# A change to a kernel

A Trainium2 kernel in raw Bass. Each change is traced through the code before it is run; then its result is given, and at the end why.

## The inputs

From the reference program:

~~~python
D_MODEL = 2048
BATCH = 1
SEQ = 256
DEPTH = 1
N_HEADS = 16
HEAD_DIM = 128
D_ATTN = N_HEADS * HEAD_DIM
MOBA_BLOCK = 256
MOBA_TOPK = 3
Q_CHUNK = 16
ROPE_THETA = 500000.0
ROT_DIM = HEAD_DIM // 4
D_RNN = 2048
N_RNN_BLOCKS = 16
RNN_BLOCK = D_RNN // N_RNN_BLOCKS
CONV_WIDTH = 4
LRU_C = 8.0
MEM_LEN = 256
MEM_HEADS = 4
MEM_HEAD_DIM = 128
D_MEM = MEM_HEADS * MEM_HEAD_DIM
D_FF = -(-8 * D_MODEL // (3 * 256)) * 256
IN_WIDTH = 2 * D_RNN + 3 * D_ATTN + 2 * D_MODEL
RMS_EPS = 1e-6
NEG_INF = -1e30
kernel_name = "hawk_moba_gated_hybrid"
_drawn_inputs = setup_inputs
def setup_inputs(seed: int = 0) -> dict:
    key = jax.random.key(seed)
    ks = jax.random.split(key, 32)
    f32 = jnp.float32
    def nrm(k, shape, fan_in):
        return jax.random.normal(k, shape, f32) * (fan_in ** -0.5)
    def gain(k, shape):
        return 1.0 + 0.02 * jax.random.normal(k, shape, f32)
    def bias(k, shape):
        return 0.01 * jax.random.normal(k, shape, f32)
    L = DEPTH
    x = jax.random.normal(ks[0], (BATCH, SEQ, D_MODEL), f32)
    mem = jax.random.normal(ks[1], (BATCH, MEM_LEN, D_MODEL), f32)
    offset = jax.random.randint(ks[2], (BATCH, 1), 0, 1024, dtype=jnp.int32)
    positions = (offset + jnp.arange(SEQ, dtype=jnp.int32)[None, :]).astype(jnp.int32)
    a_init = jax.random.uniform(ks[3], (L, D_RNN), f32, 0.9, 0.999)
    lru_lambda = jnp.log(a_init) - jnp.log1p(-a_init)
    return {
        "x": x,
        "mem": mem,
        "positions": positions,
        "norm_mix_g": gain(ks[4], (L, D_MODEL)),
        "w_in": nrm(ks[5], (L, D_MODEL, IN_WIDTH), D_MODEL),
        "conv_w": nrm(ks[6], (L, CONV_WIDTH, D_RNN), CONV_WIDTH),
        "conv_b": bias(ks[7], (L, D_RNN)),
        "lru_w_a": nrm(ks[8], (L, N_RNN_BLOCKS, RNN_BLOCK, RNN_BLOCK), RNN_BLOCK),
        "lru_b_a": bias(ks[9], (L, D_RNN)),
        "lru_w_i": nrm(ks[10], (L, N_RNN_BLOCKS, RNN_BLOCK, RNN_BLOCK), RNN_BLOCK),
        "lru_b_i": bias(ks[11], (L, D_RNN)),
        "lru_lambda": lru_lambda,
        "w_rnn_proj": nrm(ks[12], (L, D_RNN, D_MODEL), D_RNN),
        "w_attn_proj": nrm(ks[13], (L, D_ATTN, D_MODEL), D_ATTN),
        "w_mix_out": nrm(ks[14], (L, D_MODEL, D_MODEL), D_MODEL),
        "norm_xq_g": gain(ks[15], (L, D_MODEL)),
        "norm_mem_g": gain(ks[16], (L, D_MODEL)),
        "w_xq": nrm(ks[17], (L, D_MODEL, D_MEM), D_MODEL),
        "w_xkv": nrm(ks[18], (L, D_MODEL, 2 * D_MEM), D_MODEL),
        "w_xo": nrm(ks[19], (L, D_MEM, D_MODEL), D_MEM),
        "norm_ffn_g": gain(ks[20], (L, D_MODEL)),
        "w_ffn_gate": nrm(ks[21], (L, D_MODEL, D_FF), D_MODEL),
        "w_ffn_up": nrm(ks[22], (L, D_MODEL, D_FF), D_MODEL),
        "w_ffn_down": nrm(ks[23], (L, D_FF, D_MODEL), D_FF),
        "norm_final_g": gain(ks[24], (D_MODEL,)),
    }
def setup_inputs(seed=0):
    import zlib
    import numpy as np
    out = dict(_drawn_inputs(seed))
    spreads = {}
    factors = {'norm_mix_g': 7.397,
     'conv_b': 7.219,
     'lru_b_a': 8.0,
     'lru_b_i': 8.0,
     'norm_xq_g': 8.0,
     'norm_mem_g': 8.0,
     'norm_ffn_g': 16.387,
     'norm_final_g': 8.076}
    for name, (base, spread) in spreads.items():
        noise = np.random.default_rng([zlib.crc32(name.encode()), seed]).standard_normal(out[name].shape)
        drawn = base * np.exp(spread * noise) if base else spread * noise
        out[name] = __import__('jax').numpy.asarray(drawn.astype(out[name].dtype))
    for name, factor in factors.items():
        out[name] = (out[name] * factor).astype(out[name].dtype)
    return out
~~~

## The kernel

This version passes the check below. Parts that the changes do not touch are left out, as marked.

~~~python
import numpy as np
import concourse.bass as bass
from concourse import mybir
from contextlib import ExitStack
F32 = mybir.dt.float32
F32R = mybir.dt.float32r
I32 = mybir.dt.int32
ALU = mybir.AluOpType
ACT = mybir.ActivationFunctionType
AX = mybir.AxisListType.X
P = 128
SEQ, D, F, MEM = 256, 2048, 5632, 256
TT = SEQ // P
GW = 512
KG = D // GW
NB = GW // P
KT = D // P
R = 4
LEAD = R
CK = 2
CG = KT // CK
WARM_UP = 4
EPS = 1e-6
ATT_SCALE = float(P) ** -0.5
FA, FB = 6, 5
ROT = 16
IN_COLS = {"xr": 0, "yr": D, "q": 2 * D, "k": 3 * D, "v": 4 * D, "g_rnn": 5 * D, "g_attn": 6 * D}
GELU_C = 0.7978845608028654
TWO_PI = 6.283185307179586
MAGIC = 12582912.0
PI_PARTS = [6.25, 0.03125, 0.0019340515136718750]
PI_PARTS.append(TWO_PI - sum(PI_PARTS))
GROUPS = []
for _j in range(KG):
    GROUPS += [("g_rnn", _j, KT), ("xr", _j, KT), ("yr", _j, KT)]
GROUPS += [("k", 0, KT)]
GROUPS += [("rnn_out", _j, KT) for _j in range(KG)]
GROUPS += [("q", 0, KT), ("v", 0, KT), ("g_attn", 0, KT)]
for _j in range(1, KG):
    GROUPS += [("k", _j, KT), ("q", _j, KT), ("v", _j, KT), ("g_attn", _j, KT)]
GROUPS += [("attn_out", _j, KT) for _j in range(KG)]
GROUPS += [("mix", _j, KT) for _j in range(KG)]
GROUPS += [("mem_k", 0, KT), ("mem_q", 0, KT), ("mem_v", 0, KT)]
GROUPS += [("cross_out", _j, NB) for _j in range(KG)]
UP_PLAN = "O0 O1 W3 O2 O4 W5 O6 O7".split()
PLAIN_UP = [f"O{_kp}" for _kp in range(CG)]
DOWN_PLAN = {("a", 0): "O0 O1 O3 O5 W2 O6 O7 W4 O8 O9 O10 O11".split(),
             ("a", 2): "O0 O1 W2 O3 O5 W4 O7 O8 W6 O9 O10 O11".split(),
             ("b", 0): "O0 O1 O3 O5 W2 O6 W4 O7 O8 O9".split()}
X_SUMS = [int(_step[1:]) for _step in UP_PLAN if _step[0] == "W"]
F_SUMS = {_part: sorted({int(_step[1:]) for (_of, _j), _plan in DOWN_PLAN.items() if _of == _part for _step in _plan if _step[0] == "W"})
          for _part in ("a", "b")}
N0, GI, END, KIND, STEPS = {}, {}, {}, {}, {}
_n = _g = 0
for _stage, _j, _tiles in GROUPS:
    N0[_stage, _j], GI[_stage, _j], END[_stage, _j] = _n, _g, _n + _tiles // CK
    _n, _g = _n + _tiles // CK, _g + 1
def steps_of(plan):
    steps = []
    for step in plan:
        kp = int(step[1:])
        steps += [("O", kp, 0), ("O", kp, 1)] if step[0] == "O" else [("A", kp, 0), ("B", kp, 1), ("C", kp, None), ("D", kp, None)]
    return steps
PLACED = []
for _part, _groups in (("a", FA), ("b", FB)):
    for _j in range(_groups):
        PLACED.append((("gate_" + _part, _j), ("up_" + _part, _j), PLAIN_UP if (_part, _j) == ("a", 0) else UP_PLAN))
    for _j in range(0, KG if _part == "a" else KG // 2, 2):
        PLACED.append((("down_" + _part, _j), ("down_" + _part, _j + 1), DOWN_PLAN[_part, _j]))
    if _part == "b":
        PLACED += [(("down_b", _j), None, None) for _j in range(KG // 2, KG)]
for _first, _second, _plan in PLACED:
    if _second is None:
        N0[_first], GI[_first], END[_first] = _n, _g, _n + FB * NB // CK
        _n, _g = _n + FB * NB // CK, _g + 1
        continue
    STEPS[_first] = steps_of(_plan)
    for _c, (_kind, _kp, _half) in enumerate(STEPS[_first]):
        KIND[_n + _c] = _kind
    N0[_first], GI[_first], GI[_second] = _n, _g, _g + 1
    _n, _g = _n + len(STEPS[_first]), _g + 2
    END[_first], END[_second] = _n - 1, _n
CHUNKS = _n
LOADED = [_n for _n in range(CHUNKS) if KIND.get(_n) not in ("C", "D")]
LOAD_OF = {_n: _load for _load, _n in enumerate(LOADED)}
SUMMED = {_kind: sorted(_n for _n in KIND if KIND[_n] == _kind) for _kind in "CD"}
SUM_OF = {_n: _w + 1 for _kind in "CD" for _w, _n in enumerate(SUMMED[_kind])}
FIRST_SUM = {_first: next((_kp for _kind, _kp, _ in _steps if _kind == "A"), None) for _first, _steps in STEPS.items()}
def last_sum(first):
    kinds = [kind for kind, _, _ in STEPS[first]]
    return len(kinds) - 1 - kinds[::-1].index("D") if "D" in kinds else None
LAST_HALVES = [slice(D - GW, D - GW // 2), slice(D - GW // 2, D)]
OUT_PARTS = [slice(0, GW), slice(GW, D - GW), slice(D - GW, D)]
CW, CB, BA, BI, LAM = 0, 4, 5, 6, 7
def build(nc, dram):
    ctx = ExitStack()
    with ctx:
        sems = {}
        def sem(name):
            if name not in sems:
                sems[name] = ctx.enter_context(nc.semaphore(name))
            return sems[name]
        K1 = 1024
        total = 207 * K1
        ctx.enter_context(nc.sbuf_tensor("arena", [P, total], mybir.dt.uint8))
        arena = nc.sbuf_base - total
        top = [0]
        def region(size):
            top[0] += size
            assert top[0] <= total
            return arena + top[0] - size
        def at(name, offset, shape, dt=F32):
            return nc.alloc_sbuf_tensor_at(name, [P] + shape, dt, offset=offset)
        def new(name, shape, dt=F32):
            size = 4 * int(np.prod(shape))
            return at(name, region((size + 31) // 32 * 32), shape, dt)
        raw = new("w_raw", [R, CK, GW])
        whi = new("w_hi", [R, CK, GW], F32R)
        wlo = new("w_lo", [R, CK, GW], F32R)
        xhi = new("x_hi", [KT, SEQ], F32R)
        xlo = new("x_lo", [KT, SEQ], F32R)
        U, V, G, S = region(32 * K1), region(32 * K1), region(16 * K1), region(16 * K1)
        vhi, vlo = at("v_hi", V, [KT, SEQ], F32R), at("v_lo", V + 16 * K1, [KT, SEQ], F32R)
        inner_hi = at("inner_hi", U, [FA * NB, SEQ], F32R)
        inner_lo = at("inner_lo", V, [FA * NB, SEQ], F32R)
        mhi, mlo = at("merged_hi", U, [KT, SEQ], F32R), at("merged_lo", U + 16 * K1, [KT, SEQ], F32R)
        rtok = at("rnn_tok", U, [TT, GW])
        conv = at("conv_T", U + 4 * K1, [NB, SEQ])
# ... lines 129 to 156 left out
        STAGE = [region(4 * K1), region(4 * K1)]
# ... lines 158 to 160 left out
        LW = region(8 * K1)
# ... lines 162 to 165 left out
        PAD = region(4 * NB * (4 + SEQ))
# ... lines 167 to 195 left out
        gps = [ctx.enter_context(nc.psum_tensor(f"group{p}", [P, TT, GW], F32)) for p in range(2)]
        side = [ctx.enter_context(nc.psum_tensor(f"side{p}", [P, NB, SEQ], F32)) for p in range(2)]
# ... lines 198 to 203 left out
        START = 1
        def slot_of(n):
            return n % R, n // R
        def raw_of(n):
            return LOAD_OF[n] % R, LOAD_OF[n] // R
        def buf_of(g):
            return g % 2, g // 2
        def wait_product(engine, end):
            s, used = slot_of(end - 1)
            engine.wait_ge(w_used[s], START + used + 1)
        def wait_taken(engine, g):
            p, before = buf_of(g)
            engine.wait_ge(taken[p], START + before + 1)
        block = ctx.enter_context(nc.Block())
        @block.sync
        def _(sync):
            def load(n, w, row, col):
                s, _ = raw_of(n)
                if LOAD_OF[n] >= R:
                    earlier, used = slot_of(LOADED[LOAD_OF[n] - R])
                    sync.wait_ge(w_ready[earlier], START + used + 1)
                sync.dma_start(raw[:, s], w[row:row + CK * P, col:col + GW].rearrange("(k p) n -> p k n", p=P)).then_inc(raw_full[s], 16)
            def group(n, w, col, rows_=KT, row0=0):
                for c in range(rows_ // CK):
                    load(n + c, w, row0 + c * CK * P, col)
            def pair(first, ws, row0, cols):
                for c, (_, kp, half) in enumerate(STEPS[first]):
                    if half is not None:
                        load(N0[first] + c, ws[half], row0 + kp * CK * P, cols[half])
            def x_pair(c):
                sync.dma_start(xT_in[:, c * CK:(c + 1) * CK, :], dram["x_T"][:, c * CK:(c + 1) * CK, :]).then_inc(sem(f"xT_loaded{c}"), 16)
            w_in = dram["w_in"]
            def in_group(name, j):
                group(N0[name, j], w_in, IN_COLS[name] + j * GW)
# ... lines 238 to 269 left out
            for part, f0, groups in (("a", 0, FA), ("b", FA, FB)):
                for j in range(groups):
                    pair(("gate_" + part, j), (dram["w_ffn_gate"], dram["w_ffn_up"]), 0, ((f0 + j) * GW,) * 2)
                for q in range(0, KG if part == "a" else KG // 2, 2):
                    pair(("down_" + part, q), (dram["w_ffn_down"],) * 2, f0 * GW, (q * GW, (q + 1) * GW))
            for q in range(KG // 2, KG):
# ... lines 276 to 282 left out
        def _(pool):
            G_ = nc.gpsimd
# ... lines 285 to 288 left out
            def then(inst):
                chain[0] += 1
                inst.then_inc(sem("pool_chain"), 1)
                pool.wait_ge(sem("pool_chain"), chain[0])
            def root_of(name):
                pool.wait_ge(sem("var_" + name), 1)
                G_.tensor_tensor(rstd[name][:, :], var[name][:, :], pw[:, :], ALU.pow).then_inc(sem("rstd_" + name), 1)
            def rstd_of_mean(name, value):
                pool.wait_ge(sem(name + "_mean"), value)
                then(G_.tensor_scalar(var[name][:, :], ss[name][:, :], EPS, None, ALU.add))
                then(G_.tensor_tensor(rstd[name][:, :], var[name][:, :], pw[:, :], ALU.pow))
                G_.tensor_scalar(hrstd[name][:, :], rstd[name][:, :], 0.5, None, ALU.mult).then_inc(sem("rstd_" + name), 1)
            def block_params(j):
                if j >= 2:
                    pool.wait_ge(sem("rnn_lo"), j - 1)
                G_.tensor_copy(pj[j % 2][:, 0:BA + 1, :], params[:, 0:BA + 1, j * NB:(j + 1) * NB])
                for row, src in ((BI, half_bi), (LAM, neg_sp4)):
                    last = G_.tensor_copy(pj[j % 2][:, row, :], src[:, j * NB:(j + 1) * NB])
                last.then_inc(sem("pj_ready"), 1)
# ... lines 308 to 340 left out
        def _(pe):
            for signal in w_used:
                pe.sem_inc(signal, START)
            def products(out, h, l, s, k, start, stop):
                nc.tensor.matmul(out, h, whi[:, s, k, :], start=start, stop=False)
                nc.tensor.matmul(out, h, wlo[:, s, k, :], start=False, stop=False)
                return nc.tensor.matmul(out, l, whi[:, s, k, :], start=False, stop=stop)
# ... lines 348 to 362 left out
            def pair_of(first, xh, xl, sh, sl, sums):
# ... lines 364 to 366 left out
                for c, (kind, kp, half) in enumerate(steps):
# ... lines 368 to 373 left out
                    if kind == "O":
                        p = (p0, p1)[half]
                        for k in range(CK):
                            for tt, tok in enumerate((tok0, tok1)):
                                last = products(gps[p][:, tt, :], xh[:, k0 + k, tok], xl[:, k0 + k, tok], s, k,
                                                c < 2 and k == 0, c >= len(steps) - 2 and k == CK - 1)
                    else:
                        w = sums.index(kp)
                        begin, end = kp == order[0], kp == order[-1]
# ... lines 383 to 394 left out
            def transpose(src, dst, done):
                for k in range(NB):
                    for tt in range(TT):
                        last = nc.tensor.transpose(dst[:, k, tt * P:(tt + 1) * P], src[:, tt, k * P:(k + 1) * P], ident)
                last.then_inc(sem(done), 1)
            def yr_T(j):
                wait_taken(pe, GI["yr", j])
                pe.wait_ge(sem("r_z"), j + 1)
                transpose(rtok, side[0], "yr_T")
# ... lines 404 to 421 left out
            for j in range(KG):
                if j == 0:
                    first_chunk()
                for c in gemm_of("g_rnn", j, xhi, xlo, first=1 if j == 0 else 0):
                    if j == 0:
                        pe.wait_ge(sem("x_lo"), c + 2)
# ... lines 428 to 453 left out
            for j in range(KG):
                for c in gemm_of("rnn_out", j, vhi, vlo):
                    if j == 0 and c in (0, 6):
                        pe.wait_ge(sem("rnn_lo"), KG - 1 if c == 0 else KG)
            for j in range(KG):
                if j > 0:
# ... lines 460 to 495 left out
            def merge_T(j):
                pe.wait_ge(sem("merged"), j + 1)
                transpose(stage[j % 2], side[j % 2], "merged_T")
            def res_T(name, g, j):
                wait_taken(pe, g)
                transpose(xres[:, :, j * GW:(j + 1) * GW], side[j % 2], name + "_T")
            for j in range(KG):
                for c in gemm_of("attn_out", j, vhi, vlo):
                    if j == 0 and c in (0, 6):
                        pe.wait_ge(sem("attn_lo"), KG - 1 if c == 0 else KG)
                    if c == 2 and j >= 1:
                        merge_T(j - 1)
            for j in range(KG):
                for c in gemm_of("mix", j, mhi, mlo):
                    if c == 2:
                        if j == 0:
                            merge_T(KG - 1)
                        else:
                            res_T("x1", GI["mix", j - 1], j - 1)
                    if c == 6 and j == 0:
                        pe.wait_ge(sem("merged_lo"), KG)
            pe.wait_ge(sem("mem_lo"), KG - 1)
            for c in gemm_of("mem_k", 0, vhi, vlo):
                if c == 6:
                    pe.wait_ge(sem("mem_lo"), KG)
                if c == 2:
                    res_T("x1", GI["mix", KG - 1], KG - 1)
            pe.wait_ge(sem("x1_lo"), KG)
            for c in gemm_of("mem_q", 0, xhi, xlo):
                if c == 2:
                    wait_taken(pe, GI["mem_k", 0])
                    transpose(ktok, side[0], "ck_T_ps")
            for c in gemm_of("mem_v", 0, vhi, vlo):
                if c == 1:
                    wait_taken(pe, GI["mem_q", 0])
                    transpose(qtok, side[1], "cq_T_ps")
                if c == 2:
                    pe.wait_ge(sem("ck_T"), 1)
                    pe.wait_ge(sem("cq_T"), 1)
                    for tt in range(TT):
                        for b in range(NB):
                            last = nc.tensor.matmul(side[tt][:, b, :], qT[:, b, tt * P:(tt + 1) * P], kT[:, b, :], start=True, stop=True)
                    last.then_inc(sem("cscores"), 1)
                if c == 7:
                    pe.wait_ge(sem("cprob"), TT)
                    for m in range(MEM // P):
                        for b in range(NB):
                            for tt in range(TT):
                                last = nc.tensor.transpose(side[m][:, b, tt * P:(tt + 1) * P], cprob[:, tt, b, m * P:(m + 1) * P], ident)
                    last.then_inc(sem("cprob_T_ps"), 1)
            pe.wait_ge(sem("cprob_T0"), 1)
            pe.wait_ge(sem("cprob_T1"), 1)
            for half in range(2):
                pe.wait_ge(sem("cv0"), half + 1)
                pe.wait_ge(sem("cv1"), half + 1)
                for b in (2 * half, 2 * half + 1):
                    for m in range(MEM // P):
                        last = nc.tensor.matmul(side[half][:, b, :], vtok[:, m, b * P:(b + 1) * P], cprobT[:, m, b, :], start=m == 0, stop=m == 1)
                last.then_inc(sem("cross_o"), 1)
            for j in range(KG):
                for c in gemm_of("cross_out", j, chi, clo, NB):
                    if j == 0:
                        pe.wait_ge(sem("cross_lo"), c + 1)
                    if c == 1 and j >= 1:
                        res_T("x2", GI["cross_out", j - 1], j - 1)
            def inner_T(i):
                pe.wait_ge(sem("inner_tok"), i)
                transpose(stage[0], side[0], "inner_T")
            folds, sums_made, inners = 0, min(1, len(X_SUMS)), 0
            pe.wait_ge(sem("x2_lo"), 2)
            for part, groups in (("a", FA), ("b", FB)):
                for j in range(groups):
                    first = ("gate_" + part, j)
                    for c, kind, kp in pair_of(first, xhi, xlo, xs_hi, xs_lo, X_SUMS):
                        if c == 2 and (part, j) == ("a", 0):
                            res_T("x2", GI["cross_out", KG - 1], KG - 1)
                        if c == 3 and j > 0:
                            inners += 1
                            inner_T(inners)
                        if (part, j, kind) == ("a", 0, "O") and kp in (4, 6):
                            pe.wait_ge(sem("x2_lo"), KG - 1 if kp == 4 else KG)
                        if kind == "A" and kp == FIRST_SUM[first]:
                            pe.wait_ge(sem("sums_lo"), 1)
                            if folds:
                                pe.wait_ge(sem("folded"), folds)
                        if kind == "D" and kp == FIRST_SUM[first] and inners:
                            pe.wait_ge(sem("inner_lo"), inners)
                    if last_sum(first) is not None:
                        folds += 1
                sums_made += len(F_SUMS[part])
                for q in range(0, KG if part == "a" else KG // 2, 2):
                    for c, kind, kp in pair_of(("down_" + part, q), inner_hi, inner_lo, fs_hi, fs_lo, F_SUMS[part]):
                        if c == 3 and q == 0:
                            inners += 1
                            inner_T(inners)
                        if kind == "A" and kp == FIRST_SUM["down_" + part, q]:
                            pe.wait_ge(sem("sums_lo"), sums_made)
                            pe.wait_ge(sem("inner_lo"), inners)
                            if folds:
                                pe.wait_ge(sem("folded"), folds)
                    if last_sum(("down_" + part, q)) is not None:
                        folds += 1
            for c in gemm_of("down_b", KG // 2, inner_hi, inner_lo, FB * NB):
                pass
            n, tiles = N0["down_b", KG - 1], FB * NB
            p, before = buf_of(GI["down_b", KG - 1])
            held = tiles // CK - R
            for c in range(held):
                if c == 0:
                    pe.wait_ge(taken[p], START + before)
                s, used = slot_of(n + c)
                pe.wait_ge(w_ready[s], START + used + 1)
                for k in range(CK):
                    kt = c * CK + k
                    for tt in range(TT):
                        tok = slice(tt * P, (tt + 1) * P)
                        nc.tensor.matmul(gps[p][:, tt, :], inner_hi[:, kt, tok], whi[:, s, k, :], start=kt == 0, stop=False)
                        nc.tensor.matmul(gps[p][:, tt, :], inner_hi[:, kt, tok], wlo[:, s, k, :], start=False, stop=False)
                        last = nc.tensor.matmul(gps[p][:, tt, :], inner_lo[:, kt, tok], whi[:, s, k, :], start=False, stop=False)
                last.then_inc(w_used[s], 1)
            for tt in range(TT):
                tok = slice(tt * P, (tt + 1) * P)
                for c in range(held, tiles // CK):
                    s, used = slot_of(n + c)
                    if tt == 0:
                        pe.wait_ge(w_ready[s], START + used + 1)
                    for k in range(CK):
                        kt = c * CK + k
                        nc.tensor.matmul(gps[p][:, tt, :], inner_hi[:, kt, tok], whi[:, s, k, :], start=False, stop=False)
                        nc.tensor.matmul(gps[p][:, tt, :], inner_hi[:, kt, tok], wlo[:, s, k, :], start=False, stop=False)
                        last = nc.tensor.matmul(gps[p][:, tt, :], inner_lo[:, kt, tok], whi[:, s, k, :], start=False, stop=kt == tiles - 1)
                last.then_inc(sem("last_product"), 1)
        @block.scalar
        def _(act):
            def splits(n, count):
                for c in range(count):
                    yield c
                    m = n + c + LEAD
                    if m < CHUNKS:
                        s, used = slot_of(m)
                        if m in LOAD_OF:
                            r, turn = raw_of(m)
                            src = raw[:, r]
                            act.wait_ge(raw_full[r], 16 * (turn + 1))
                        else:
                            src = w_sums[:, "CD".index(KIND[m])]
                            act.wait_ge(sem("sum_" + KIND[m]), SUM_OF[m])
                        ks = slice(1, 2) if KIND.get(m) == "B" else slice(0, CK)
                        act.wait_ge(w_used[s], START + used)
                        nc.scalar.activation(whi[:, s, ks], src[:, ks], ACT.Copy).then_inc(hi_ready[s], 1)
            def evac(g, end, dst, scale, func):
                p, _ = buf_of(g)
                wait_product(act, end)
                for tt in range(TT):
                    last = nc.scalar.activation(dst[tt], gps[p][:, tt, :], func, scale=scale[:, tt:tt + 1])
                last.then_inc(taken[p], 1)
            def toks(x):
                return [x[:, tt, :] for tt in range(TT)]
            def copy(dst, src, ready, value, done):
                act.wait_ge(sem(ready), value)
                nc.scalar.activation(dst, src, ACT.Copy).then_inc(sem(done), 1)
            def gained_hi(src, gain, dst_hi, j, ready, value, done, signal_after=()):
                act.wait_ge(sem(ready), value)
                for b in range(NB):
                    kt = j * NB + b
                    last = nc.scalar.activation(dst_hi[:, kt, :], src[:, b, :], ACT.Copy, scale=gains[:, gain, kt:kt + 1])
                    if b == NB - 1 or b in signal_after:
                        last.then_inc(sem(done), 1)
            squared = [0]
            def squares(src, name, j):
                if squared[0]:
                    act.wait_ge(sem("squared"), squared[0])
                for tt in range(TT):
                    last = nc.scalar.activation(junk[:, tt, :], src[:, tt, j * GW:(j + 1) * GW], ACT.Square, accum_out=ss[name][:, tt, j:j + 1])
                last.then_inc(sem("squared"), 1)
                squared[0] += 1
            def first_hi(s):
                act.wait_ge(raw_full[s], 16)
                nc.scalar.activation(whi[:, s], raw[:, s], ACT.Copy).then_inc(hi_ready[s], 1)
            def x_hi(c):
                act.wait_ge(sem(f"xT_loaded{c}"), 16)
                for kt in range(c * CK, (c + 1) * CK):
                    last = nc.scalar.activation(xhi[:, kt, :], xT_in[:, kt, :], ACT.Copy, scale=gains[:, 0, kt:kt + 1])
                last.then_inc(sem("x_hi"), 1)
# ... lines 680 to 697 left out
            def evac_in(stage, j, dst, scale, func):
                evac(GI[stage, j], END[stage, j], dst, scale, func)
# ... lines 700 to 722 left out
            for j in range(KG):
                for c in splits(N0["g_rnn", j], CG):
                    if j == 0:
                        if c < R:
                            x_hi(R + c)
                        else:
                            q = slice((c - R) * NB, (c - R + 1) * NB)
                            nc.scalar.activation(x_sq[:, q, :], xT_in[:, q, :], ACT.Square).then_inc(sem("x_squared"), 1)
                        if c == 5:
                            act.dma_start(consts[:, :], dram["consts"]).then_inc(sem("consts_loaded"), 16)
                            act.dma_start(pos_i[:, :], dram["positions"].rearrange("(t p) -> p t", p=P), allow_slow_non_contiguous=True)\
                                .then_inc(sem("consts_loaded"), 16)
                    else:
                        rnn_tail(c, j - 1)
                for c in splits(N0["xr", j], CG):
                    if j == 0 and c == 5:
                        act.wait_ge(sem("x_sums"), 1)
                        nc.scalar.activation(ss["x"][:, :], side[1][:, 0, 0:TT], ACT.Copy, scale=1.0 / D).then_inc(sem("x_mean"), 1)
                    if c == (6 if j == 0 else 0):
                        if j == 0:
                            act.wait_ge(sem("rstd_x"), 1)
# ... lines 744 to 783 left out
            def mem_squares(tt):
                act.wait_ge(sem("mem_tok_loaded"), 16 * (tt + 1))
                nc.scalar.activation(mem_tok[:, :], mem_tok[:, :], ACT.Square, accum_out=var["mem"][:, tt:tt + 1]).then_inc(sem("mem_squared"), 1)
                act.wait_ge(sem("mem_squared"), tt + 1)
                nc.scalar.activation(ss["mem"][:, tt:tt + 1], var["mem"][:, tt:tt + 1], ACT.Copy, scale=1.0 / D).then_inc(sem("mem_mean"), 1)
# ... lines 789 to 824 left out
            def merge_hi(j):
                act.wait_ge(sem("merged_T"), j + 1)
                nc.scalar.activation(mhi[:, j * NB:(j + 1) * NB, :], side[j % 2][:, :, :], ACT.Copy, scale=0.5).then_inc(sem("merged_hi"), 1)
# ... lines 828 to 831 left out
            for j in range(KG):
                for c in splits(N0["mix", j], CG):
                    if c == 2:
                        if j == 0:
                            merge_hi(KG - 1)
                            act.dma_start(memT_in[:, :, :], dram["mem_T"]).then_inc(sem("memT_loaded"), 16)
                        else:
                            gained_hi(side[(j - 1) % 2], 1, xhi, j - 1, "x1_T", j, "x1_hi")
                            squares(xres, "x1", j - 1)
# ... lines 841 to 850 left out
                if c == 2:
                    copy(kT[:, :, :], side[0][:, :, :], "ck_T_ps", 1, "ck_T")
            for c in splits(N0["mem_v", 0], CG):
                if c == 0:
                    act.wait_ge(sem("rstd_x1"), 1)
                    evac_in("mem_q", 0, toks(qtok), rstd["x1"], ACT.Copy)
                if c == 1:
                    copy(qT[:, :, :], side[1][:, :, :], "cq_T_ps", 1, "cq_T")
                if c in (3, 4):
                    tt = c - 3
                    act.wait_ge(sem("cneg_max"), tt + 1)
                    for b in range(NB):
                        last = nc.scalar.activation(cprob[:, tt, b, :], side[tt][:, b, :], ACT.Exp, scale=ATT_SCALE,
                                                    bias=nmax[:, tt, b:b + 1], accum_out=psum_[:, tt, b:b + 1])
                    last.then_inc(sem("cprob_exp"), 1)
                if c == 7:
                    act.wait_ge(sem("cprob_T_ps"), 1)
                    nc.scalar.activation(cprobT[:, 0], side[0][:, :, :], ACT.Copy).then_inc(sem("cprob_T0"), 1)
                    wait_product(act, END["mem_v", 0])
                    for half in (slice(0, GW // 2), slice(GW // 2, GW)):
                        nc.scalar.activation(vtok[:, 0, half], gps[buf_of(GI["mem_v", 0])[0]][:, 0, half], ACT.Copy, scale=rstd["mem"][:, 0:1])\
                            .then_inc(sem("cv0"), 1)
                    for half in range(2):
                        two = slice(2 * half, 2 * half + 2)
                        act.wait_ge(sem("cross_o"), half + 1)
                        nc.scalar.activation(chi[:, two, :], side[half][:, two, :], ACT.Copy).then_inc(sem("cross_hi"), 1)
            for j in range(KG):
                for c in splits(N0["cross_out", j], 2):
                    if c == 1 and j >= 1:
                        gained_hi(side[(j - 1) % 2], 3, xhi, j - 1, "x2_T", j, "x2_hi")
                        squares(xres, "x2", j - 1)
            made = [0, 0, 0]
            def gate_tanh(first):
                wait_taken(act, GI[first])
                for tt in range(TT):
                    last = nc.scalar.activation(silu[:, tt, :], fold[:, 0, tt, :], ACT.Tanh, scale=hrstd["x2"][:, tt:tt + 1])
                last.then_inc(sem("tanh"), 1)
            def inner_split(kt0, summed):
                made[0] += 1
                act.wait_ge(sem("inner_T"), made[0])
                if summed:
                    nc.scalar.activation(f_in[:, :, :], side[0][:, 0:CK, :], ACT.Copy)
                nc.scalar.activation(inner_hi[:, kt0:kt0 + NB, :], side[0][:, :, :], ACT.Copy).then_inc(sem("inner_hi"), 1)
            def sums_hi(dst, src):
                made[1] += 1
                act.wait_ge(sem("sums"), made[1])
                nc.scalar.activation(dst, src, ACT.Copy).then_inc(sem("sums_hi"), 1)
            def first_fold(first, c):
                if last_sum(first) is not None and c == last_sum(first) + 1:
                    wait_product(act, N0[first] + c)
                    nc.scalar.activation(fold[:, 0, 0, :], P1, ACT.Copy).then_inc(sem("fold_copied"), 1)
            for part, groups in (("a", FA), ("b", FB)):
                for j in range(groups):
                    first = ("gate_" + part, j)
                    summed = 2 * (j - 1) in F_SUMS[part]
                    for c in splits(N0[first], len(STEPS[first])):
                        first_fold(first, c)
                        if (part, j) == ("a", 0):
                            if c == 2:
                                gained_hi(side[1], 3, xhi, KG - 1, "x2_T", KG, "x2_hi")
                                squares(xres, "x2", KG - 1)
                            if c == 7 and X_SUMS:
                                sums_hi(xs_hi[:, :, :, :], x_sum[:, :, :, :])
                        if j > 0:
                            if c == 0:
                                gate_tanh(("gate_" + part, j - 1))
                            if c == 3:
                                inner_split((j - 1) * NB, summed)
                            if c == 5 and summed:
                                sums_hi(fs_hi[:, F_SUMS[part].index(2 * (j - 1))], f_sum[:, :, :])
                for q in range(0, KG if part == "a" else KG // 2, 2):
                    first = ("down_" + part, q)
                    for c in splits(N0[first], len(STEPS[first])):
                        first_fold(first, c)
                        if c == 0 and q == 0:
                            gate_tanh(("gate_" + part, groups - 1))
                        if c == 3 and q == 0:
                            inner_split((groups - 1) * NB, False)
            for q in range(KG // 2, KG):
                for c in splits(N0["down_b", q], FB * 2):
                    if c == 1:
                        wait_taken(act, GI["down_b", q - 1])
                        squares(xres, "x3", 0 if q == KG // 2 else KG - 2)
                    if c == 3 and q == KG // 2:
                        squares(xres, "x3", 1)
            act.wait_ge(sem("squared"), squared[0])
            act.wait_ge(sem("gained"), KG - 1)
            for tt in range(TT):
                for h, cols in enumerate(LAST_HALVES):
                    act.wait_ge(sem("last_added"), tt * 2 + h + 1)
                    nc.scalar.activation(junk[:, tt, cols.start - (D - GW):cols.stop - (D - GW)], xres[:, tt, cols], ACT.Square,
                                         accum_out=ss["x3"][:, tt, KG - 1 + h:KG + h]).then_inc(sem("last_squared"), 1)
                act.wait_ge(sem("rstd_x3"), tt + 1)
                cols = OUT_PARTS[1]
                nc.scalar.activation(xres[:, tt, cols], xres[:, tt, cols], ACT.Copy, scale=rstd["x3"][:, tt:tt + 1]).then_inc(sem("out_middle"), 1)
                act.wait_ge(sem("out_middle"), tt + 1)
                act.dma_start(dram["out"][tt * P:(tt + 1) * P, cols], xres[:, tt, cols]).then_inc(sem("out_stored"), 16)
        @block.vector
        def _(dve):
            V_ = nc.vector
            for signal in (*w_ready, *taken):
                dve.sem_inc(signal, START)
            def splits(n, count):
                for c in range(count):
                    yield c
                    m = n + c + LEAD
                    if m < CHUNKS:
                        s, used = slot_of(m)
                        if KIND.get(m) == "A":
                            weight_sums(m)
                        ks = slice(1, 2) if KIND.get(m) == "B" else slice(0, CK)
                        src = raw[:, raw_of(m)[0]] if m in LOAD_OF else w_sums[:, "CD".index(KIND[m])]
                        dve.wait_ge(hi_ready[s], used + 1)
                        V_.tensor_tensor(wlo[:, s, ks], src[:, ks], whi[:, s, ks].bitcast(F32), ALU.subtract).then_inc(w_ready[s], 1)
            tiles = raw[:, :, :, :].rearrange("p s k n -> p (s k) n")
            def weight_sums(m):
                for half in range(2):
                    r, turn = raw_of(m + half)
                    dve.wait_ge(raw_full[r], 16 * (turn + 1))
                w = SUM_OF[m + 2]
                for kind, n in (("C", m + 2), ("D", m + 3)):
                    if w > 1:
                        s, used = slot_of(SUMMED[kind][w - 2])
# ... lines 974 to 980 left out
            def then(inst):
                chain[0] += 1
                inst.then_inc(sem("vector_chain"), 1)
                dve.wait_ge(sem("vector_chain"), chain[0])
            def marked(inst):
                chain[0] += 1
                inst.then_inc(sem("vector_chain"), 1)
                return chain[0]
            marks = {}
            def gained_lo(src, gain, hi, lo, j, name):
                dve.wait_ge(sem(name + "_hi"), j + 1)
                for b in range(NB):
                    kt = j * NB + b
                    last = V_.scalar_tensor_tensor(lo[:, kt, :], src[:, b, :], gains[:, gain, kt:kt + 1], hi[:, kt, :].bitcast(F32), ALU.mult, ALU.subtract)
                last.then_inc(sem(name + "_lo"), 1)
            def variance(name):
                dve.wait_ge(sem("squared"), KG * ORDER[name])
                then(V_.tensor_reduce(var[name][:, :], ss[name][:, :, :], AX, ALU.add))
                V_.tensor_scalar(var[name][:, :], var[name][:, :], 1.0 / D, EPS, ALU.mult, ALU.add).then_inc(sem("var_" + name), 1)
            ORDER = {"x1": 1, "x2": 2, "x3": 3}
            def halve(name):
                dve.wait_ge(sem("rstd_" + name), 1)
                then(V_.tensor_scalar(hrstd[name][:, :], rstd[name][:, :], 0.5, None, ALU.mult))
                then(V_.tensor_tensor(silu_scale[:, :], hrstd[name][:, :], rstd[name][:, :], ALU.mult))
# ... lines 1005 to 1016 left out
                def first_lo(s):
                    dve.wait_ge(hi_ready[s], 1)
                    V_.tensor_tensor(wlo[:, s], raw[:, s], whi[:, s].bitcast(F32), ALU.subtract).then_inc(w_ready[s], 1)
# ... lines 1020 to 1028 left out
            def x_lo(c):
                dve.wait_ge(sem("x_hi"), c + 2)
                for kt in range(c * CK, (c + 1) * CK):
                    last = V_.scalar_tensor_tensor(xlo[:, kt, :], xT_in[:, kt, :], gains[:, 0, kt:kt + 1], xhi[:, kt, :].bitcast(F32), ALU.mult, ALU.subtract)
                last.then_inc(sem("x_lo"), 1)
# ... lines 1034 to 1048 left out
                    dve.wait_ge(sem("vector_chain"), marks["ix"])
# ... lines 1050 to 1057 left out
                    dve.wait_ge(sem("vector_chain"), marks["scanned"])
# ... lines 1059 to 1063 left out
            def add_squares(dst, src, squares_in):
                dve.wait_ge(sem("x_squared"), squares_in)
                then(V_.tensor_tensor(x_sq[:, dst, :], x_sq[:, dst, :], x_sq[:, src, :], ALU.add))
# ... lines 1067 to 1159 left out
                            .then_inc(sem("vector_chain"), 1)
# ... lines 1161 to 1163 left out
                        dve.wait_ge(sem("vector_chain"), marks["masked"])
# ... lines 1165 to 1178 left out
            def merge(j):
                p, before = buf_of(GI["attn_out", j])
                cols = slice(j * GW, (j + 1) * GW)
                wait_product(dve, END["attn_out", j])
                wait_taken(dve, GI["g_attn", KG - 1])
                V_.scalar_tensor_tensor(stage[j % 2][:, :, :], sig_attn[:, :, cols], 1.0, gps[p][:, :, :], ALU.add, ALU.mult).then_inc(taken[p], 1)
                dve.wait_ge(taken[p], START + before + 1)
                V_.tensor_tensor(stage[j % 2][:, :, :], stage[j % 2][:, :, :], gated[:, :, cols], ALU.add).then_inc(sem("merged"), 1)
            def merge_lo(j):
                kts = slice(j * NB, (j + 1) * NB)
                dve.wait_ge(sem("merged_hi"), j + 1)
                V_.scalar_tensor_tensor(mlo[:, kts, :], side[j % 2][:, :, :], 0.5, mhi[:, kts, :].bitcast(F32), ALU.mult, ALU.subtract)\
                    .then_inc(sem("merged_lo"), 1)
            def add_group(g, end, j):
                p, _ = buf_of(g)
                cols = slice(j * GW, (j + 1) * GW)
                wait_product(dve, end)
                V_.tensor_tensor(xres[:, :, cols], xres[:, :, cols], gps[p][:, :, :], ALU.add).then_inc(taken[p], 1)
# ... lines 1197 to 1202 left out
            for j in range(KG):
                for c in splits(N0["mix", j], CG):
                    if c == 3:
                        if j == 0:
                            merge_lo(KG - 1)
                        else:
                            gained_lo(side[(j - 1) % 2], 1, xhi, xlo, j - 1, "x1")
                    if c == 6:
# ... lines 1211 to 1247 left out
                for c in splits(N0["cross_out", j], 2):
                    if c == 1 and j >= 1:
                        gained_lo(side[(j - 1) % 2], 3, xhi, xlo, j - 1, "x2")
                    if c == 1:
                        add_group(GI["cross_out", j], END["cross_out", j], j)
            made = [0, 0, 0, 0]
            def sums_of(dst, src):
                A11, A21, A12, A22 = src[..., 0, 0:P], src[..., 0, P:2 * P], src[..., 1, 0:P], src[..., 1, P:2 * P]
                then(V_.tensor_tensor(dst[..., 0, :], A21, A22, ALU.subtract))
                V_.tensor_tensor(dst[..., 2, :], A21, A11, ALU.subtract)
                then(V_.tensor_tensor(dst[..., 1, :], A11, dst[..., 0, :], ALU.subtract))
                V_.tensor_tensor(dst[..., 3, :], A12, dst[..., 1, :], ALU.subtract).then_inc(sem("sums"), 1)
            def sums_lo(dst, src, hi):
                made[2] += 1
                dve.wait_ge(sem("sums_hi"), made[2])
                V_.tensor_tensor(dst, src, hi.bitcast(F32), ALU.subtract).then_inc(sem("sums_lo"), 1)
            def gate_silu():
                made[0] += 1
                dve.wait_ge(sem("tanh"), made[0])
                marks["silu"] = marked(V_.scalar_tensor_tensor(silu[:, :, :], silu[:, :, :], 1.0, fold[:, 0], ALU.add, ALU.mult))
            def inner_tok():
                dve.wait_ge(sem("vector_chain"), marks["silu"])
                for tt in range(TT):
                    last = V_.scalar_tensor_tensor(stage[0][:, tt, :], fold[:, 1, tt, :], silu_scale[:, tt:tt + 1], silu[:, tt, :], ALU.mult, ALU.mult)
                last.then_inc(sem("inner_tok"), 1)
            def inner_rest(kt0):
                made[1] += 1
                dve.wait_ge(sem("inner_hi"), made[1])
                V_.tensor_tensor(inner_lo[:, kt0:kt0 + NB, :], side[0][:, :, :], inner_hi[:, kt0:kt0 + NB, :].bitcast(F32), ALU.subtract)\
                    .then_inc(sem("inner_lo"), 1)
            def fold_rest(first, c):
                at_ = last_sum(first)
                if at_ is not None and c == at_ + 1:
                    made[3] += 1
                    dve.wait_ge(sem("fold_copied"), made[3])
                    wait_product(dve, N0[first] + c)
                    then(V_.tensor_tensor(fold[:, 1, 0, :], fold[:, 0, 0, :], P6, ALU.subtract))
                    then(V_.tensor_tensor(fold[:, 0, 1, :], fold[:, 1, 0, :], P7, ALU.subtract))
                if at_ is not None and c == at_ + 2:
                    V_.tensor_tensor(fold[:, 1, 1, :], Q5, fold[:, 0, 1, :], ALU.subtract)
                    then(V_.tensor_tensor(fold[:, 1, 0, :], Q5, fold[:, 1, 0, :], ALU.subtract))
                    dve.sem_inc(sem("folded"), 1)
            def join(first, half, end):
                p, _ = buf_of(GI[first] + half)
                wait_product(dve, end)
                if last_sum(first) is None:
                    V_.tensor_copy(fold[:, half], gps[p][:, :, :]).then_inc(taken[p], 1)
                else:
                    V_.tensor_tensor(fold[:, half], fold[:, half], gps[p][:, :, :], ALU.add).then_inc(taken[p], 1)
            for part, groups in (("a", FA), ("b", FB)):
                for j in range(groups):
                    first = ("gate_" + part, j)
                    summed = 2 * (j - 1) in F_SUMS[part]
                    count = len(STEPS[first])
                    for c in splits(N0[first], count):
                        fold_rest(first, c)
                        if (part, j) == ("a", 0):
                            if c == 3:
                                gained_lo(side[1], 3, xhi, xlo, KG - 1, "x2")
                                variance("x2")
                                halve("x2")
                            if c == 6 and X_SUMS:
                                picked = [x[:, :, :].rearrange("p (j b) t -> p j b t", b=NB)[:, 1:3, 2:4, :].bitcast(F32) for x in (xhi, xlo)]
                                then(V_.tensor_tensor(both[:, :, :, :], picked[0], picked[1], ALU.add))
                                sums_of(x_sum, both)
                            if c == 9 and X_SUMS:
                                sums_lo(xs_lo[:, :, :, :], x_sum[:, :, :, :], xs_hi[:, :, :, :])
                        if j > 0:
                            if c == 0:
                                gate_silu()
                                inner_tok()
                            if c == 3:
                                inner_rest((j - 1) * NB)
                            if c == 4 and summed:
                                sums_of(f_sum, f_in)
                            if c == 6 and summed:
                                w = F_SUMS[part].index(2 * (j - 1))
                                sums_lo(fs_lo[:, w], f_sum[:, :, :], fs_hi[:, w])
                        if c == count - 2:
                            join(first, 0, END[first])
                        if c == count - 1:
                            join(first, 1, END["up_" + part, j])
                for q in range(0, KG if part == "a" else KG // 2, 2):
                    first = ("down_" + part, q)
                    count = len(STEPS[first])
                    for c in splits(N0[first], count):
                        fold_rest(first, c)
                        if c == 0 and q == 0:
                            gate_silu()
                            inner_tok()
                        if c == 3 and q == 0:
                            inner_rest((groups - 1) * NB)
                        if last_sum(first) is not None and c in (last_sum(first) + 3, last_sum(first) + 4):
                            tt = c - last_sum(first) - 3
                            cols = xres[:, tt, q * GW:(q + 2) * GW].rearrange("p (h n) -> p h n", h=2)
                            then(V_.tensor_tensor(cols, cols, fold[:, :, tt, :], ALU.add))
                        if c >= count - 2:
                            h = c - (count - 2)
                            add_group(GI["down_" + part, q + h], END["down_" + part, q + h], q + h)
            def gained(j):
                dve.wait_ge(sem("gain_final_loaded"), 16)
                dve.wait_ge(sem("squared"), 2 * KG + j + 1)
                cols = slice(j * GW, (j + 1) * GW)
                V_.tensor_tensor(xres[:, :, cols], xres[:, :, cols], gain_final[:, cols].unsqueeze(1).to_broadcast([P, TT, GW]), ALU.mult)\
                    .then_inc(sem("gained"), 1)
            for q in range(KG // 2, KG):
                for c in splits(N0["down_b", q], FB * 2):
                    if c == 4:
                        gained(0 if q == KG // 2 else KG - 2)
                    if c == 6 and q == KG // 2:
                        gained(1)
                    if c == 6 and q == KG - 1:
                        then(V_.tensor_reduce(base[:, :], ss["x3"][:, :, 0:KG - 1], AX, ALU.add))
                        then(V_.tensor_scalar(base[:, :], base[:, :], 1.0 / D, EPS, ALU.mult, ALU.add))
                    if c == FB * 2 - 1 and q == KG // 2:
                        add_group(GI["down_b", q], END["down_b", q], q)
            last_group = slice((KG - 1) * GW, D)
            p, _ = buf_of(GI["down_b", KG - 1])
            for tt in range(TT):
                dve.wait_ge(sem("last_product"), tt + 1)
                for cols in LAST_HALVES:
                    V_.tensor_tensor(xres[:, tt, cols], xres[:, tt, cols], gps[p][:, tt, cols.start - (D - GW):cols.stop - (D - GW)], ALU.add)\
                        .then_inc(sem("last_added"), 1)
                dve.wait_ge(sem("last_squared"), tt * 2 + 1)
                then(V_.scalar_tensor_tensor(base[:, tt:tt + 1], ss["x3"][:, tt, KG - 1:KG], 1.0 / D, base[:, tt:tt + 1], ALU.mult, ALU.add))
                dve.wait_ge(sem("last_squared"), tt * 2 + 2)
                V_.scalar_tensor_tensor(var["x3"][:, tt:tt + 1], ss["x3"][:, tt, KG:KG + 1], 1.0 / D, base[:, tt:tt + 1], ALU.mult, ALU.add)\
# ... lines 1375 to 1380 left out
NAMES = ["x", "mem", "positions", "norm_mix_g", "w_in", "conv_w", "conv_b", "lru_w_a", "lru_b_a", "lru_w_i", "lru_b_i",
         "lru_lambda", "w_rnn_proj", "w_attn_proj", "w_mix_out", "norm_xq_g", "norm_mem_g", "w_xq", "w_xkv", "w_xo",
         "norm_ffn_g", "w_ffn_gate", "w_ffn_up", "w_ffn_down", "norm_final_g"]
PARAMS = ["conv_b", "lru_b_a", "lru_b_i", "lru_lambda", "norm_mix_g", "norm_xq_g", "norm_mem_g", "norm_ffn_g"]
def constants():
    c = np.zeros((P, 3 * P + ROT), np.float32)
    c[:, 0:P] = np.eye(P)
    c[:, 2 * P:3 * P] = np.where(np.arange(P)[None, :] > np.arange(P)[:, None], -1e30, 0.0)
    c[:, 3 * P:] = np.power(np.float32(500000.0), -np.arange(ROT, dtype=np.float32) / np.float32(ROT))
    return c
def kernel(**inputs):
# ... lines 1392 to 1408 left out
    for name, a in arrays.items():
        tensors[name[3:]] = nc.dram_tensor(name, a.shape, mybir.dt.from_np(a.dtype), kind="ExternalInput").ap()
    tensors["out"] = nc.dram_tensor("out", (SEQ, D), F32, kind="ExternalOutput").ap()
# ... lines 1412 to 1415 left out
~~~

## The check

Each version is built for the chip and then run in the instruction-level simulator with its race detector on. The run must end, and the outputs must be finite and agree with the reference within bounds. A version can fail by a data race, a semaphore race, a deadlock, NaN or inf, wrong values, a read of memory that it has not written, or a refusal by the build. The simulator fills memory that was never written with NaN and refuses most reads of bytes that still belong to an earlier tile. The race detector takes semaphore waits and drains, with what follows from them, as order. Queue order serves between TensorE's matmuls and transposes, except in the row-tile case below; on another engine it does not order a compute instruction's write after an earlier compute instruction's read, whatever the distance. It also counts as data races, when nothing orders them, two engines on one PSUM bank and 32-partition quadrant, reads included; two matmuls from different row tiles of one tiling mode into one bank and quadrant; and two Pool instructions in which different Q7 cores both read or both write the same 16 partitions, the cores being counted from each operand's start partition. A wait on an engine's compute instruction covers its earlier compute instructions. Most reads of SBUF or PSUM bytes last written under another tensor's name are refused, padding included.

## Change 1, to the kernel above

~~~diff
--- before.py
+++ after.py
@@ -43,9 +43,9 @@
 GROUPS += [("mem_k", 0, KT), ("mem_q", 0, KT), ("mem_v", 0, KT)]
 GROUPS += [("cross_out", _j, NB) for _j in range(KG)]
 UP_PLAN = "O0 O1 W3 O2 O4 W5 O6 O7".split()
-PLAIN_UP = [f"O{_kp}" for _kp in range(CG)]
-DOWN_PLAN = {("a", 0): "O0 O1 O3 O5 W2 O6 O7 W4 O8 O9 O10 O11".split(),
-             ("a", 2): "O0 O1 W2 O3 O5 W4 O7 O8 W6 O9 O10 O11".split(),
+FIRST_UP_PLAN = "O0 O1 O2 O4 W3 O5 O6 O7".split()
+DOWN_PLAN = {("a", 0): "O0 O1 O3 W2 O5 O7 W4 O8 W6 O9 O10 O11".split(),
+             ("a", 2): "O0 O1 W2 O3 O5 W4 O7 W6 O9 W8 O10 O11".split(),
              ("b", 0): "O0 O1 O3 O5 W2 O6 W4 O7 O8 O9".split()}
 X_SUMS = [int(_step[1:]) for _step in UP_PLAN if _step[0] == "W"]
 F_SUMS = {_part: sorted({int(_step[1:]) for (_of, _j), _plan in DOWN_PLAN.items() if _of == _part for _step in _plan if _step[0] == "W"})
@@ -64,7 +64,7 @@
 PLACED = []
 for _part, _groups in (("a", FA), ("b", FB)):
     for _j in range(_groups):
-        PLACED.append((("gate_" + _part, _j), ("up_" + _part, _j), PLAIN_UP if (_part, _j) == ("a", 0) else UP_PLAN))
+        PLACED.append((("gate_" + _part, _j), ("up_" + _part, _j), FIRST_UP_PLAN if (_part, _j) == ("a", 0) else UP_PLAN))
     for _j in range(0, KG if _part == "a" else KG // 2, 2):
         PLACED.append((("down_" + _part, _j), ("down_" + _part, _j + 1), DOWN_PLAN[_part, _j]))
     if _part == "b":
@@ -575,6 +575,7 @@
                         if (part, j, kind) == ("a", 0, "O") and kp in (4, 6):
                             pe.wait_ge(sem("x2_lo"), KG - 1 if kp == 4 else KG)
                         if kind == "A" and kp == FIRST_SUM[first]:
+                            pe.wait_ge(sem("x2_lo"), KG)
                             pe.wait_ge(sem("sums_lo"), 1)
                             if folds:
                                 pe.wait_ge(sem("folded"), folds)
@@ -909,7 +910,7 @@
                             if c == 2:
                                 gained_hi(side[1], 3, xhi, KG - 1, "x2_T", KG, "x2_hi")
                                 squares(xres, "x2", KG - 1)
-                            if c == 7 and X_SUMS:
+                            if c == 1:
                                 sums_hi(xs_hi[:, :, :, :], x_sum[:, :, :, :])
                         if j > 0:
                             if c == 0:
@@ -1306,11 +1307,12 @@
                                 gained_lo(side[1], 3, xhi, xlo, KG - 1, "x2")
                                 variance("x2")
                                 halve("x2")
-                            if c == 6 and X_SUMS:
+                            if c == 0:
+                                dve.wait_ge(sem("x2_lo"), KG - 1)
                                 picked = [x[:, :, :].rearrange("p (j b) t -> p j b t", b=NB)[:, 1:3, 2:4, :].bitcast(F32) for x in (xhi, xlo)]
                                 then(V_.tensor_tensor(both[:, :, :, :], picked[0], picked[1], ALU.add))
                                 sums_of(x_sum, both)
-                            if c == 9 and X_SUMS:
+                            if c == 2:
                                 sums_lo(xs_lo[:, :, :, :], x_sum[:, :, :, :], xs_hi[:, :, :, :])
                         if j > 0:
                             if c == 0:
~~~

### Trace

1. The hunks in order.
- Hunk 1: `PLAIN_UP` goes and `FIRST_UP_PLAN` comes, with one W step (W3). `DOWN_PLAN["a", 0]` gains W6 and `DOWN_PLAN["a", 2]` gains W8, both reordered. These feed `STEPS`, `KIND`, `N0`, `SUM_OF`, `F_SUMS` and `last_sum`.
- Hunk 2: `("gate_a", 0)` uses the new plan.
- Hunk 3: PE adds `pe.wait_ge(sem("x2_lo"), KG)` before the first A of a pair.
- Hunk 4: ACT moves `sums_hi(xs_hi...)` from c 7 to c 1.
- Hunk 5: DVE moves the x sums from c 6 to c 0 behind `x2_lo` >= 3, and `sums_lo` from c 9 to c 2.

2. Do the new plans cover every kp once? FIRST_UP: 0,1,2,4,3,5,6,7, all eight of CG = 8. Down a0: 0,1,3,2,5,7,4,8,6,9,10,11, all twelve of FA*NB/CK = 12. Down a2: 0,1,2,3,5,4,7,6,9,8,10,11, all twelve. An O gives 2 steps and a W gives 4, so the counts are 18, 30 and 32. The first two and the last two steps are still O steps, which the start test `c < 2` and the stop test `c >= len(steps) - 2` need. Coverage is complete.

3. `F_SUMS["a"]` grows from [2, 4, 6] to [2, 4, 6, 8]; b keeps [2, 4]. The sum of kp 8 is made where 2*(j-1) = 8, that is j = 5, and FA = 6 reaches it: ACT c 3 fills `f_in`, DVE c 4 makes `f_sum`, ACT c 5 writes `fs_hi[:, 3]`, DVE c 6 writes `fs_lo[:, 3]`. PE's `sums_made` becomes 1 + 4 = 5, and DVE makes 1 + 4 `sums_lo` increments. The allocation of `fs_hi` and `fs_lo` is in left-out lines, so their extent and the space total cannot be formed. The semaphore counts agree.

4. Are the x sums at c 0 fed? `picked` takes j 1:3, b 2:4, which is kt 6, 7, 10, 11, kp 3 and 5, equal to `X_SUMS` from UP_PLAN. These lie in groups j 1 and 2. `gained_lo` in cross_out runs for j-1 = 0, 1, 2, so `x2_lo` is 3 before c 0 and the wait for KG - 1 = 3 is met by earlier DVE instructions. That `x2_lo` increment follows `x2_hi`, so both xhi and xlo are ordered. What `both` and `xs_hi` alias is left out. The data are written.

5. Can the moved waits form a cycle? DVE c 0 signals `sums`; ACT c 1 waits for it and signals `sums_hi`; DVE c 2 waits for that. ACT c 2 waits for `x2_T` = 4, from PE c 2, whose weights were split by earlier steps (LEAD = 4). ACT then signals `x2_hi`, DVE c 3 signals `x2_lo` = 4, and PE at step 8 (A of W3) waits for 4. PE at O4, step 6, waits for 3, already there. `folds` is 0 there and is not awaited. No cycle shows in the printed lines; `weight_sums` and `pair_of` are partly left out.

6. Does the W3 of gate_a 0 collide with side[1]? `res_T("x2", ..., 3)` puts x2_T in side[1], read by ACT `gained_hi` and DVE `gained_lo`. The added PE wait for `x2_lo` = KG comes after both reads, before any W product. For gate_a 1, `inner_T(1)` waits for `inner_tok`, which DVE issues after reading the folds at steps 12 and 13 of gate_a 0, and these were closed with `then`. Closed by those waits.

7. Fold timing in each plan. `fold_rest` runs at last_sum + 1 and + 2; in down pairs the fold is added to `xres` at last_sum + 3 and + 4; `add_group` runs at count - 2 and count - 1.
- FIRST_UP: W3 is steps 8 to 11, last_sum 11; folds at 12 and 13, joins at 16 and 17. Clear.
- Down a0: W2 6-9, W4 14-17, W6 20-23, last_sum 23; folds at 24 and 25, adds at 26 and 27, `add_group` at 28 and 29. Clear.
- Down a2: O0 0-1, O1 2-3, W2 4-7, O3 8-9, O5 10-11, W4 12-15, O7 16-17, W6 18-21, O9 22-23, W8 24-27, O10 28-29, O11 30-31. last_sum is 27; folds at 28 and 29, adds at 30 and 31, `add_group` also at 30 and 31.
In the version before, a2's W6 stood at 20-23, so adds at 26 and 27 preceded `add_group` at 28. The two now interleave.

8. What does DVE issue at steps 30 and 31 of ("down_a", 2)?
- c 30: `then(V_.tensor_tensor(cols, cols, fold[:, :, tt, :], ALU.add))` with tt 0, on `xres[:, 0, 1024:2048]`, awaited. Then `add_group` for j = 2: `xres[:, :, 1024:1536]` += gps, both tt, incrementing `taken[p]` with no wait after it.
- the split for m = n + 34: wait `hi_ready[s]`, then a `wlo` write.
- c 31: `then(...)` with tt 1, reading and writing `xres[:, 1, 1024:2048]`.
The bytes `xres[:, 1, 1024:1536]` are written by `add_group` at c 30 and read and written again at c 31.

9. Does any wait between them order the pair? `then` waits only after its own instruction. The only DVE wait in between is `hi_ready` for chunk n + 34, the third step of gate_b 0, an O kind, so `weight_sums` is not called. That signal comes from ACT after `raw_full` and `w_used[s]` of chunk n + 30. PE used chunk n + 30 before `add_group` could begin, since `wait_product` for END = n + 31 needs that same chunk. A wait on `taken[p]` for this group would belong to a user of the next group in that buffer, and none precedes `hi_ready` for n + 34: PE's use of n + 30 belongs to the old group. ACT at steps 28 to 31 has `first_fold` at 28 only. `add_group(j = 3)` at c 31 waits on the product, and comes after the update anyway. So nothing orders the completion of the c 30 `add_group` before the c 31 access.

10. Could DVE queue order serve? The Trainium skill's VectorE page says the drain between vector operations does not make a same-engine read-after-write safe and that a semaphore is needed; one intervening operation cured the measured cases there, but the check counts only semaphore waits and drains as order. The `wlo` operation in between is not awaited, and its `w_ready` increment is not waited on by DVE. The pair stays unordered.

11. A second look at c 31 itself: the tt 1 add is closed by `then` before `add_group(j = 3)` on `xres[:, :, 1536:2048]`, so that pair is ordered. Down b0: last_sum 17, adds at 20 and 21, `add_group` at 22 and 23, unchanged. Down a0 is clear as in step 7. The fault sits only in the a2 pair.

12. Weighing: the unordered `xres` update at step 31 of ("down_a", 2) is fixed by the plan's numbers and holds on every schedule. The extent of `fs_hi` and the aliases of `both` stay unseen and carry no finding. The forecast is a data race between `add_group` at step 30 and the fold add at step 31.

Verdict before the run: it fails with a data race (chance of passing: 6 in 100).

### Result

The version failed with a data race.

~~~text
RaceCondition: Single-core race (core 0)
READ(x_res_82) without proper synchronization with prior op WRITE(x_res_82) which is DVE instruction #1025, but this READ is only synchronized with DVE instructions through #1024.
Prior Instruction I-14995 : DVE TensorTensor wait:S[w_used2]>=134 out=[dt.float32@x_res_82_set+1024:[[4096, 128], [2048, 2], [1, 512]]] in=[dt.float32@x_res_82_set+1024:[[4096, 128], [2048, 2], [1, 512]], dt.float32@group1_set:[[1024, 128], [1, 1024]]] op=AluOpType.add  update:S[taken1]++1
Current Instruction I-14998 : DVE TensorTensor out=[dt.float32@x_res_82_set+3072:[[4096, 128], [1, 1024]]] in=[dt.float32@x_res_82_set+3072:[[4096, 128], [1, 1024]], dt.float32@fold_87_set+512:[[2048, 128], [1024, 2], [1, 512]]] op=AluOpType.add  update:S[vector_chain]++1
~~~

## Trying a fix

Steps 8 and 9 found it. I-14995, DVE #1025, is `add_group` of ("down_a", 2), writing columns 1024:1536; I-14998 is the tt 1 fold add reading them at step 31. DVE must wait for `taken[1]` before that read, which keeps the new plan.

~~~diff
--- before.py
+++ after.py
@@ -1342,4 +1342,6 @@
                         if last_sum(first) is not None and c in (last_sum(first) + 3, last_sum(first) + 4):
                             tt = c - last_sum(first) - 3
+                            if c == count - 1:
+                                wait_taken(dve, GI[first])
                             cols = xres[:, tt, q * GW:(q + 2) * GW].rearrange("p (h n) -> p h n", h=2)
                             then(V_.tensor_tensor(cols, cols, fold[:, :, tt, :], ALU.add))
~~~

The count START + before + 1 is reached exactly when `add_group` of ("down_a", 2) completes, so the wait can end and orders the tt 1 update. Later increments of that semaphore come after it in DVE's program. Only this plan meets the condition. The remaining risk is a fault hidden in `gate_b` or later, where slot phases moved, or wrong values from the extra W steps; the left-out parts of `pair_of` and `weight_sums` leave some doubt. Chance of passing: 88 in 100.

The patched version passed the check.

The run confirms that awaiting `taken[1]` before the `tt` 1 fold add orders the pair, and that no other fault the check sees lies behind it; the patched version was not run on a chip. The patch cures the fault and keeps all of change 1. The same wait straight after `add_group` at c 30 would also serve.

## Why change 1 failed

The deciding rule, that two DVE instructions on the same bytes, at least one of them a write, need a wait or a drain between them, comes from the check and the message. Before the change each fold add was closed by `then` and both came ahead of the first `add_group`, so no fold add followed its unawaited write in that pair, and the second `add_group` is on other columns.

On a chip harm is unclear: the VectorE page measured stale same-engine reads, but one intervening DVE operation removed them, and a `wlo` subtract stands between.

The trace in hindsight. The forecast was right. Steps 7 to 9 decided it, and they hold. So do the recounts: 18, 30 and 32 steps, five `sums_lo`, m = n + 34 an O step. Step 6 rested on left-out definitions of `P1`, `P6`, `P7` and `Q5` and on which banks `pair_of` uses; step 3 left the extent of `fs_hi` open, and step 4 the aliases of `both` and `xs_hi`. The patched version keeps W8, `FIRST_UP_PLAN` and the moved sums and passes, which settles those doubts, and step 5's about a cycle, for the simulator.

To carry over. When a plan string sets the step at which work is issued, recompute every derived step, here `last_sum` + 3 and + 4 against `count` - 2. Where two windows that update the same SBUF columns come to overlap, look for a wait or a drain between each two vector instructions that touch the same bytes.
